# A change to a kernel

A Trainium2 kernel in raw Bass. Each change is traced through the code before it is run; then its result is given, and at the end why.

## The inputs

From the reference program:

~~~python
D_MODEL = 1024
BATCH = 1
SEQ = 2048
DEPTH = 2
DEC_BATCH = 8
DEC_SEQ = 16
PAST_LEN = 128
CHUNK = 64
N_PAST_CHUNKS = 8
PAST_BAND = N_PAST_CHUNKS * CHUNK
BAND = (N_PAST_CHUNKS + 1) * CHUNK
MIX_WIDTH = 3 * D_MODEL // 4
X_WIDTH = D_MODEL // 4
D_INNER = MIX_WIDTH + X_WIDTH
HD_A = 64
H_A = MIX_WIDTH // HD_A
REL_CLIP = 128
DK_B = 128
DV_B = 128
H_B = MIX_WIDTH // DK_B
H_X = 4
HD_X = X_WIDTH // H_X
N_MEM = 256
N_MIXERS = 2
N_A = (DEPTH + 1) // 2
N_B = DEPTH // 2
D_PROJ = 3 * MIX_WIDTH + X_WIDTH + D_INNER
EPS = 1e-6
NEG = -1e30
F32 = jnp.float32
kernel_name = 'hybrid_streaming_encoder_step'
_drawn_inputs = setup_inputs
def setup_inputs(seed: int = 0) -> dict:
    key = jax.random.key(seed)
    ks = jax.random.split(key, 18)
    band_len = min(PAST_BAND, PAST_LEN)
    def nrm(k, shape, s=1.0):
        return s * jax.random.normal(k, shape, F32)
    return {
        'x_prompt': nrm(ks[0], (BATCH, SEQ, D_MODEL)),
        'x_sample': nrm(ks[1], (DEC_BATCH, DEC_SEQ, D_MODEL)),
        'cache_a_k': nrm(ks[2], (N_A, DEC_BATCH, band_len, H_A, HD_A)),
        'cache_a_v': nrm(ks[3], (N_A, DEC_BATCH, band_len, H_A, HD_A)),
        'state_b': nrm(ks[4], (N_B, DEC_BATCH, H_B, DK_B, DV_B), 0.3),
        'cache_mem_k': nrm(ks[5], (DEPTH, DEC_BATCH, N_MEM, H_X, HD_X)),
        'cache_mem_v': nrm(ks[6], (DEPTH, DEC_BATCH, N_MEM, H_X, HD_X)),
        'mem_prompt': nrm(ks[7], (BATCH, N_MEM, D_MODEL)),
        'ln_g': 1.0 + nrm(ks[8], (DEPTH, D_MODEL), 0.02),
        'w_in': nrm(ks[9], (DEPTH, D_MODEL, D_PROJ), D_MODEL ** -0.5),
        'w_out': nrm(ks[10], (DEPTH, D_INNER, D_MODEL), D_INNER ** -0.5),
        'rel_bias_table': nrm(ks[11], (N_A, H_A, 2 * REL_CLIP + 1), 0.5),
        'lower_bounds': nrm(ks[12], (N_B, MIX_WIDTH)),
        'hgrn_norm_g': 1.0 + nrm(ks[13], (N_B, MIX_WIDTH), 0.02),
        'mem_norm_g': 1.0 + nrm(ks[14], (DEPTH, D_MODEL), 0.02),
        'w_mem_kv': nrm(ks[15], (DEPTH, D_MODEL, 2 * X_WIDTH), D_MODEL ** -0.5),
        'final_g': 1.0 + nrm(ks[16], (D_MODEL,), 0.02),
    }
def setup_inputs(seed=0):
    import zlib
    import numpy as np
    out = dict(_drawn_inputs(seed))
    spreads = {}
    factors = {'hgrn_norm_g': 6.024, 'mem_norm_g': 2.773, 'final_g': 2.858}
    for name, (base, spread) in spreads.items():
        noise = np.random.default_rng([zlib.crc32(name.encode()), seed]).standard_normal(out[name].shape)
        drawn = base * np.exp(spread * noise) if base else spread * noise
        out[name] = __import__('jax').numpy.asarray(drawn.astype(out[name].dtype))
    for name, factor in factors.items():
        out[name] = (out[name] * factor).astype(out[name].dtype)
    return out
~~~

## The kernel

This version passes the check below. Parts that the changes do not touch are left out, as marked.

~~~python
from contextlib import ExitStack
import concourse.bass as bass
from concourse import mybir
F32 = mybir.dt.float32
F32R = mybir.dt.float32r
U32 = mybir.dt.uint32
ALU = mybir.AluOpType
ACT = mybir.ActivationFunctionType
AX_X = mybir.AxisListType.X
P = 128
D = 1024
KD = D // P
# ... lines 13 to 17 left out
MIX = 768
MG = MIX // P
HA, HD = 12, 64
HX = 4
NMEM = 256
# ... lines 23 to 25 left out
BAND = 640
# ... lines 27 to 52 left out
def wait(eng, sem, value):
    if not (isinstance(value, int) and value <= 0):
        eng.wait_ge(sem, value)
# ... lines 56 to 67 left out
class Semaphores:
# ... lines 69 to 72 left out
    def __call__(self, name):
        self.held.append(self.ctx.enter_context(self.nc.semaphore(name)))
        return self.held[-1]
    def software(self, name):
        return self._software.enter_context(self.nc.semaphore(name))
# ... lines 78 to 87 left out
        first = [n for n in numbers if n - 1 not in numbers]
# ... lines 89 to 94 left out
        for out, src in self.loads:
            sp.dma_start(out, src).then_inc(self.sem, 16)
    def wait(self, eng):
        eng.wait_ge(self.sem, 16 * len(self.loads))
# ... lines 99 to 109 left out
class Early:
    COUNT, TILES = 5, [TS, 0, 1, 2, 3]
# ... lines 112 to 114 left out
        self.first = Ahead(sem, "pj1_first0")
        self.first.buf = sb_far("pj1_wraw0", [P, KD, 2 * P])
        self.first.loads = [(self.first.buf[:], w_in[1].rearrange("(k p) (c n) -> c p k n", p=P, n=2 * P)[ORDER[0]])]
# ... lines 118 to 141 left out
class Opening:
    RING = 5
# ... lines 144 to 150 left out
        self.vring = sb("pb_v", [P, self.RING, MIX])
        self.raw = [sb(f"pb_raw{i}", [P, KD, P])[:] for i in range(2)]
        self.q = sb("pb_q0", [P, MG, P])
        self.xq = sb("pb_xq0", [P, 2, P])
# ... lines 155 to 171 left out
        for part, at in ((half, 511), (new, 639)):
# ... lines 173 to 181 left out
        for at, to, src, done in ((0, self.raw[0], part(mk, 0, 0), self.s_raw[0]), (1, self.raw[1], part(mk, 0, 1), self.s_raw[0]),
                                  (2, self.vspare[:, 0], part(mv, 0, 0), self.s_val[0]),
                                  (3, self.vspare[:, 1], part(mv, 0, 1), self.s_val[0]),
                                  (4, self.late[0], part(mk, 1, 0), self.s_raw[1]), (5, self.late[1], part(mk, 1, 1), self.s_raw[1]),
                                  (6, self.vspare[:, 2], part(mv, 1, 0), self.s_val[1]),
                                  (7, self.q[:], cols(GQ, MG), self.s_ldq), (8, self.xq[:], cols(GX, 2), self.s_ldq),
# ... lines 188 to 196 left out
        self.ins = sb("sm_in", [P, 4, MIX])
# ... lines 198 to 200 left out
        self.xq = sb("sm_xq", [P, 2, P])
# ... lines 202 to 219 left out
    def step(self, nc, dve, i):
        m, two = 1 << (i - 1), self.two
        if i == 1:
            dve.wait_ge(self.s_q1, 1)
        else:
            dve.wait_ge(self.s_st, i - 1)
            dve.wait_ge(self.s_ca, i - 1)
        n = MIX // (2 * m)
        tot = two(self.tm[m], 1)
        nc.vector.tensor_tensor(two(self.qm[2 * m], m)[:, :, 1], two(self.qm[m], m)[:, :, 1],
                                tot[:, :, 0].to_broadcast([P, n, m]), ALU.mult)
        nc.vector.tensor_tensor(two(self.km[2 * m], m)[:, :, 0], two(self.km[m], m)[:, :, 0],
                                tot[:, :, 1].to_broadcast([P, n, m]), ALU.mult)
        nc.vector.tensor_tensor(self.tm[2 * m].unsqueeze(2), tot[:, :, 0], tot[:, :, 1], ALU.mult).then_inc(self.s_st, 1)
    def carry(self, nc, act, i):
        m, two = 1 << (i - 1), self.two
# ... lines 236 to 242 left out
class Halves:
# ... lines 244 to 251 left out
    def slot(self, i, sb, shadowed):
# ... lines 253 to 292 left out
class Terms:
# ... lines 294 to 296 left out
    ON_DVE, ON_POOL = (0, 1, 3), (5, 6)
# ... lines 298 to 301 left out
        self.raw, self.first = [], []
# ... lines 303 to 340 left out
    def add(self, nc, eng, step):
# ... lines 342 to 347 left out
        on, done = (nc.vector, self.s_dve) if j in self.ON_DVE else (nc.gpsimd, self.s_pool)
# ... lines 349 to 370 left out
        elif j in self.PLAIN:
# ... lines 372 to 399 left out
def hybrid_encoder(nc, x_prompt, x_sample, cache_a_k, cache_a_v, state_b, cache_mem_k, cache_mem_v, mem_prompt,
# ... lines 401 to 404 left out
    with top, nc.allow_non_contiguous_dma(reason="channel vectors onto partitions, and the small bias table"):
        def dram(name, shape):
            return nc.dram_tensor(name, shape, F32, kind="Internal").ap()
        def sb_in(ctx):
            return lambda name, shape, dt=F32: ctx.enter_context(nc.sbuf_tensor(name, shape, dt))
        def sb_far_in(ctx):
            return lambda name, shape, dt=F32: ctx.enter_context(nc.sbuf_tensor(name, shape, dt, side="right"))
        def ps_in(ctx):
            return lambda name, shape, dt=F32: ctx.enter_context(nc.psum_tensor(name, shape, dt))
# ... lines 414 to 507 left out
def begin(nc, sem, sb_in, ps_in, v, x, w, x_of, keep):
# ... lines 509 to 511 left out
    RING, PIECES, PER = 5, 8, 2
# ... lines 513 to 530 left out
        at = max(0, 2 * (s - 1))
# ... lines 532 to 535 left out
    with ExitStack() as ctx:
        sb, ps = sb_in(ctx), ps_in(ctx)
# ... lines 538 to 545 left out
        TP = [[ps(f"bg_tp{i}{h}", [P, 512]) for h in range(2)] for i in range(2)]
        KV = [ps(f"bg_kv{i}", [P, 512]) for i in range(4)]
        with nc.Block() as block:
            @block.sync
            def _(sp):
                def load(s):
                    if s >= RING:
                        sp.wait_ge(s_tp, 2 * (s - RING) + 2)
                    if is_mem(s):
                        t = mem_rows(s)
                        src = v["mem_prompt"][0, t * P:(t + 1) * P]
                    else:
                        src = x_of(order[s])
# ... lines 559 to 775 left out
def project(nc, l, sem, ps_in, v, x, w, x_of, proj, keep, room, early, samp, opening):
    ident, g_ln, neg_half = v["ident"], v["g_ln"], v["neg_half"]
    ALL, TILES = PASSES * STEPS, 4 * (PASSES - 1)
# ... lines 779 to 793 left out
        at = (i - 1) % 2 * P + (SHALF if i < 3 else 0)
# ... lines 795 to 815 left out
    with ExitStack() as ctx:
        ps = ps_in(ctx)
# ... lines 818 to 831 left out
        TP = ps(f"pj{l}_tp", [P, 512])
        SPACE = [B76[:, 0], B76[:, 1], B1[:], B52[:, 1], B4[:], B52[:, 0], TP[:], B3[:]]
        BANK = [B1[:], B52[:, 1], B4[:], B52[:, 0], B3[:], B76[:, 1], B76[:, 0]]
# ... lines 835 to 853 left out
        with nc.Block() as block:
# ... lines 855 to 972 left out
            def _(act):
                def copy(step):
                    q, j = divmod(step, TERMS)
                    n = x.width(q // WPAIRS)
                    act.wait_ge(s_mm, step + 1)
                    if j == 0:
                        if q >= NOUT:
                            act.wait_ge(s_st[q % NOUT], stored(q - NOUT))
                        nc.scalar.copy(halves(q, 0, 0, "both"), twice(BANK[0][:, 0:n], n)).then_inc(s_cp, 1)
                    else:
                        row, h = (1, 0) if j == 1 else (0, 1)
                        nc.scalar.copy(half(q, row, h), BANK[j][:, 0:n]).then_inc(s_cp, 1)
# ... lines 985 to 1060 left out
            def _(dve):
                def combine(step):
# ... lines 1063 to 1065 left out
                    if j == 2:
                        dve.wait_ge(s_cp, 3 * q + 2)
                        to, what, op = halves(q, 0, 0, "down"), twice(BANK[2][:, 0:n], n), ALU.add
                    if j == 3:
                        dve.wait_ge(s_cp, 3 * q + 3)
                        dve.wait_ge(s_cb, 4 * q + 1)
                        to, what, op = halves(q, 0, 0, "both"), B52[:, :, 0:n], ALU.subtract
                    if j == 4:
                        dve.wait_ge(s_cb, 4 * q + 2)
                        to, what, op = halves(q, 0, 1, "down"), twice(BANK[4][:, 0:n], n), ALU.add
                    if j == 6:
                        dve.wait_ge(s_cb, 4 * q + 3)
                        to, what, op = halves(q, 0, 0, "both"), B76[:, :, 0:n], ALU.add
# ... lines 1079 to 1247 left out
        self.xq = sb("hg_xq", [P, 2, P])
# ... lines 1249 to 1259 left out
        for buf, src in ((self.q, self.cols(proj, GQ, MG, t)), (self.f, self.cols(proj, GK, MG, t)), (self.k, self.cols(kgate, 0, MG, t))):
# ... lines 1261 to 1265 left out
def sample_mix(nc, sem, sb_in, sb_far_in, ps_in, v, o_s, woh, wol, wor, samp, ahead):
# ... lines 1267 to 1275 left out
    s_ti, s_ia, s_tk, s_ka, s_kt, s_ke = (sem(f"sm_{n}") for n in ("ti", "ia", "tk", "ka", "kt", "ke"))
    s_sc, s_mn, s_exp, s_xt, s_xp, s_pv = (sem(f"sm_{n}") for n in ("sc", "mn", "exp", "xt", "xp", "pv"))
    s_qz, s_kz, s_o, s_kv, s_dec, s_new = (sem(f"sm_{n}") for n in ("qz", "kz", "o", "kv", "dec", "new"))
    s_sq, s_ms, s_rs, s_rx, s_wh, s_wl, s_wlp = (sem(f"sm_{n}") for n in ("sq", "ms", "rs", "rx", "wh", "wl", "wlp"))
    with ExitStack() as ctx:
        sb, ps = sb_in(ctx), ps_in(ctx)
# ... lines 1282 to 1286 left out
        raw, xq = samp.raw, samp.xq
# ... lines 1288 to 1296 left out
        mn, tot, rx = (sb(f"sm_{n}", [P, HX]) for n in ("mn", "tot", "rx"))
        qz = [sb(f"sm_qz{i}", [P, SB * P]) for i in range(2)]
        seen = sb("sm_se", [P, HX, 512])
        se = [seen[:, u] for u in range(HX)]
# ... lines 1301 to 1304 left out
        X = [XA[:, 512 * i:512 * (i + 1)] for i in range(4)]
        TP = [ps(f"sm_TP{i}", [P, 512]) for i in range(2)]
# ... lines 1307 to 1317 left out
        with nc.Block() as block:
# ... lines 1319 to 1376 left out
            def _(pe):
# ... lines 1378 to 1391 left out
                def six(src, s_done):
                    for c in range(2):
                        for h, hs, at in heads_of(c):
                            ins = nc.tensor.transpose(TP[c][:, at], src[:, hs], ident[:])
                    ins.then_inc(s_done, 1)
# ... lines 1397 to 1408 left out
                def scores(u):
                    if u == 0:
                        pe.wait_ge(s_lx, 16)
                        pe.wait_ge(s_ke, SB)
                        pe.wait_ge(s_cp, 2 * (LEVELS - 1))
                    if u == 2:
                        pe.wait_ge(s_cp, 2 * LEVELS)
                    g, po = u // 2, HD * (u % 2)
                    for qd in range(QUADS):
                        rows = slice(QR * qd, QR * (qd + 1))
                        ins = nc.tensor.matmul(score_bank(u)[rows, :], xq[po:po + HD, g, rows],
                                               kT[qd // 2][po:po + HD, g, 512 * (qd % 2):512 * (qd % 2 + 1)], start=True, stop=True)
                    ins.then_inc(s_sc, 1)
# ... lines 1422 to 1502 left out
            def _(dve):
# ... lines 1504 to 1559 left out
                for h in range(MG):
                    if h + 2 < MG:
                        spread_queries(h + 2)
                    if h == MG - 1:
                        dve.wait_ge(s_sq, MG)
                        nc.vector.tensor_scalar(ms[:], ssq[:], 1.0 / P, EPS, ALU.mult, ALU.add).then_inc(s_ms, 1)
                        dve.wait_ge(s_exp, HX)
# ... lines 1567 to 1583 left out
            def _(act):
                def keys_copy(b):
                    act.wait_ge(s_kt, b + 1)
                    nc.scalar.copy(kT[b // 4][:, :, 2 * P * (b % 4):2 * P * (b % 4 + 1)], TP[b % 2][:].rearrange("p (g n) -> p g n", g=2)).then_inc(s_ke, 1)
                def six_copy(dst, s_turned, s_done):
                    act.wait_ge(s_turned, 1)
                    for c in range(2):
                        nc.scalar.copy(dst[:, 384 * c:384 * c + 384], TP[c][:, 0:384]).then_inc(s_done, 1)
                def exp(u):
                    act.wait_ge(s_mn, u + 1)
                    nc.scalar.activation(se[u][:], se[u][:], ACT.Exp, bias=mn[:, u:u + 1], scale=-1.0,
                                         accum_out=tot[:, u:u + 1]).then_inc(s_exp, 1)
                def probs(u):
                    act.wait_ge(s_xt, u + 1)
                    nc.scalar.copy(pt[u][:], TP[u % 2][:]).then_inc(s_xp, 1)
# ... lines 1599 to 1609 left out
                def weights_high(r):
                    k = ROWS[r]
                    act.wait_ge(s_lw[r], 16)
                    act.wait_ge(s_sc, HX)
# ... lines 1614 to 1638 left out
def prompt_band(nc, l, sem, sb_in, sb_far_in, ps_in, v, early, opening):
    ident, proj, mem_kT, mem_v, seqmask = (v[n] for n in ("ident", "proj", "mem_kT", "mem_v", "seqmask"))
    PAIRS, RING, LOW = KD, Opening.RING, 3
    TILES = NT + 1
    U_ALL = TILES * PAIRS
# ... lines 1644 to 1646 left out
    s_sc, s_min, s_exp, s_rs, s_tp, s_eva, s_evd, s_pv, s_gr = (
        sem(f"pb_{n}") for n in ("sc", "min", "exp", "rs", "tp", "eva", "evd", "pv", "gr"))
    s_tv, s_va, s_vd, s_y, s_yh, s_yl, s_op, s_xadd, s_bias, s_rb = (
        sem(f"pb_{n}") for n in ("tv", "va", "vd", "y", "yh", "yl", "op", "xadd", "bias", "rb"))
    s_kt, s_kea, s_ked, s_tk, s_tka, s_tkd, s_off, s_wl, s_wh = (
        sem(f"pb_{n}") for n in ("kt", "kea", "ked", "tk", "tka", "tkd", "off", "wl", "wh"))
    s_ldk, s_ldx = ([sem(f"pb_{n}{i}") for i in range(2)] for n in ("ldk", "ldx"))
    s_ldq, s_ldv, s_ldg = ([first, sem(f"pb_{n}1")] for n, first in (("ldq", opening.s_ldq), ("ldv", opening.s_ldv), ("ldg", opening.s_ldg)))
    s_raw = opening.s_raw + [sem(f"pb_raw{i}") for i in range(3, PAIRS)]
    s_val = opening.s_val + [sem(f"pb_val{i}") for i in range(3, PAIRS)]
# ... lines 1657 to 1661 left out
    with ExitStack() as ctx:
        sb, ps = sb_in(ctx), ps_in(ctx)
# ... lines 1664 to 1676 left out
        kring = sb("pb_k", [P, MG, RING * P])
        sb("pb_held", [P, opening.HELD])
        vring, tT = opening.vring, opening.vT
        q = [opening.q, sb("pb_q1", [P, MG, P])]
        xq = [opening.xq, sb("pb_xq1", [P, 2, P])]
        gt = [opening.gate, sb("pb_gate1", [P, KD, P])]
        xt = [sb(f"pb_x{i}", [P, D]) for i in range(2)]
        se = [[sb(f"pb_se{i}{h}", [P, BAND]) for h in range(2)] for i in range(2)]
        pt = [[sb(f"pb_pt{i}{h}", [P, BAND + (P if h else 8)]) for h in range(2)] for i in range(2)]
        mn = sb("pb_mn", [P, 4])
# ... lines 1687 to 1690 left out
        rb = [sb(f"pb_rb{i}", [P, P]) for i in range(2)]
        yh = [sb("pb_yh0", [P, KD, P], F32R), yh1]
# ... lines 1693 to 1700 stand in the diff
        kspare = kring[:, 4:6, P:RING * P].rearrange("p g (b n) -> p g b n", n=P)
        own, late = opening.raw, opening.late
        offs = xt[1][:, 0:512]
        KEYS = [own, late, [opening.k2], [own[0]], [late[0]], [vspare[:, 0]], [own[0]], [late[0]]]
        VALS = [[vspare[:, 0], vspare[:, 1]], [vspare[:, 2], kspare], [opening.v2], [own[1]], [late[1]], [vspare[:, 1]],
                [vspare[:, 2]], [own[1]]]
        TURN = [OP[:], SC[0][:, 512:1024], SC[1][:, 512:1024]]
        def turned_half(p):
            at = P + p % 2 * 2 * P
            return slice(at, at + 2 * P)
        def keys_of(p, qd):
            if p == 0:
                return kring[:, qd, P:RING * P]
            return wspare[:, qd] if p == 1 else kring[:, qd, turned_half(p)]
# ... lines 1715 to 1718 left out
        def is_cross(T, p):
            return T > 0 and p >= MG
        def group_of(T, p):
            return p if T else (p - XP) % KD
        def tiles_of(T, p):
            if T == 0:
                return 4 if p < XP else 3
            return min(T, RING) if p < MG else NMEM // P
        def low_of(n):
            return min(LOW, (n + 1) // 2)
        def step(u):
            return divmod(u, PAIRS)
# ... lines 1731 to 1734 left out
        def rounds_before(p):
            return sum(rounds(i) for i in range(p))
# ... lines 1737 to 1747 stand in the diff
        with nc.Block() as block:
            @block.sync
            def _(sp):
# ... lines 1751 to 1753 left out
                def load_queries(T):
                    sp.dma_start(q[T % 2][:], cols(GQ, MG, T)).then_inc(s_ldq[T % 2], 16)
                    sp.dma_start(xq[T % 2][:], cols(GX, 2, T)).then_inc(s_ldq[T % 2], 16)
                def load_keys(T):
                    slot = T % RING
                    sp.dma_start(kring[:, :, slot * P:(slot + 1) * P], cols(GK, MG, T)).then_inc(s_ldk[T % 2], 16)
                def load_values(T):
                    wait(sp, s_tv, T)
                    sp.dma_start(tT[:], cols(GV, MG, T)).then_inc(s_ldv[T % 2], 16)
# ... lines 1763 to 1768 left out
                def cached(bufs, src, g, s_in):
# ... lines 1770 to 1789 left out
                def store_values(T):
                    sp.wait_ge(s_va, T + 1)
                    sp.wait_ge(s_vd, T + 1)
# ... lines 1793 to 1797 left out
                    sp.dma_start(out, vring[:, T % RING]).then_inc(s_vo, 16)
# ... lines 1799 to 1827 left out
                sp.wait_ge(s_sc, 2 * (PAIRS - 1))
# ... lines 1829 to 1837 left out
                for T in range(2, TILES):
                    sp.wait_ge(s_sc, 2 * PAIRS * (T - 1))
                    load_queries(T)
                    load_values(T)
                    if T > RING:
                        sp.wait_ge(s_sc, 2 * (PAIRS * (T - 1) + MG))
                    load_keys(T)
                    if T == 2:
                        sp.wait_ge(s_min, 2 * PAIRS)
# ... lines 1847 to 1851 left out
                sp.wait_ge(s_min, 2 * (PAIRS * NT + MG))
# ... lines 1853 to 1867 left out
            def _(pool):
# ... lines 1869 to 1871 left out
                def spread(u):
# ... lines 1873 to 1875 left out
                    nc.gpsimd.tensor_copy(rb[u % 2][:].rearrange("p (h n) -> p h n", n=HD),
                                          rs[:, at:at + 2].unsqueeze(2).to_broadcast([P, 2, HD])).then_inc(s_rb, 1)
                for u in range(U_ALL):
# ... lines 1879 to 1883 left out
                    pool.wait_ge(s_evd, 2 * u + 2)
# ... lines 1885 to 1901 left out
            def _(pe):
                def keys_turn(p, r):
# ... lines 1904 to 1908 left out
                    for i in range(4):
                        j = 4 * r + i
                        src = KEYS[p][j // 8][:, j % 8]
                        ins = nc.tensor.transpose(TURN[n % 3][:, i * P:(i + 1) * P], src, ident[:])
                    ins.then_inc(s_kt, 1)
                def scores_sample(u, p):
                    done = rounds_before(p + 1)
                    pe.wait_ge(s_kea, (done + 1) // 2)
                    pe.wait_ge(s_ked, done // 2)
                    wait(pe, s_min, 2 * u)
                    for qd in range(QUADS):
                        rows = slice(QR * qd, QR * (qd + 1))
                        for h in range(2):
                            po = HD * h
                            if p < XP:
                                ins = nc.tensor.matmul(SC[h][rows, 0:512], xq[0][po:po + HD, p, rows], keys_of(p, qd)[po:po + HD],
                                                       start=True, stop=True)
                                if qd == QUADS - 1:
                                    ins.then_inc(s_sc, 1)
                            else:
                                nc.tensor.matmul(SC[h][rows, 0:2 * P], q[0][po:po + HD, p - XP, rows], keys_of(p, qd)[po:po + HD],
                                                 start=True, stop=True)
                    if p >= XP:
                        if p == XP:
                            pe.wait_ge(s_ldk[0], 16)
                        for h in range(2):
                            po = HD * h
                            nc.tensor.matmul(SC[h][:, 2 * P:3 * P], q[0][po:po + HD, p - XP], kring[po:po + HD, p - XP, 0:P],
                                             start=True, stop=True).then_inc(s_sc, 1)
                def scores(u):
                    T, p = step(u)
                    if p == 0:
                        pe.wait_ge(s_ldq[T % 2], 32 * (T // 2 + 1))
                        if T:
                            pe.wait_ge(s_ldk[T % 2], 16 * (T // 2 + 1))
# ... lines 1944 to 1979 stand in the diff
                    low = low_of(n)
# ... lines 1981 to 1994 stand in the diff
                    if T == 0 and p == MG + 1 and h == 0:
                        pe.wait_ge(s_va, 2)
                        pe.wait_ge(s_vd, 2)
                    for i in range(n):
# ... lines 1999 to 2004 stand in the diff
                def values_sample(p):
                    pt_of = pt[p % 2]
                    slot = p % 4 * P
                    pe.wait_ge(s_val[p], 16 * (len(VALS[p]) + (1 if p == 1 else 0)))
                    if p >= XP:
                        for h in range(2):
                            c = (p - XP) * P + h * HD
                            nc.tensor.matmul(OB[HD * h:HD * h + HD, slot:slot + P], vring[:, 0, c:c + HD], pt_of[h][:, 2 * P:3 * P],
                                             start=True, stop=False)
                    n = 4 if p < XP else 2
                    for qd in range(QUADS):
                        at = qd * QR
                        for i in range(n):
                            if p < XP:
                                j = (2 * qd + i // 2) * 2 + i % 2
                                if p == 1 and j >= 8:
                                    src = kspare[:, (j - 8) // 4, (j - 8) % 4]
                                else:
                                    src = VALS[p][j // 8][:, j % 8]
                            else:
                                src = VALS[p][0][:, 2 * qd + i]
                            for h in range(2):
                                ins = nc.tensor.matmul(OB[HD * h:HD * h + HD, slot + at:slot + at + QR], src[:, h * HD:(h + 1) * HD],
# ... lines 2028 to 2031 left out
                def values(u):
                    T, p = step(u)
                    n = tiles_of(T, p)
                    pe.wait_ge(s_eva, 2 * u + 2)
                    pe.wait_ge(s_evd, 2 * u + 2)
# ... lines 2037 to 2041 left out
                    slot = slice(p % 4 * P, (p % 4 + 1) * P)
                    for i in range(n):
                        for h in range(2):
                            rows = slice(HD * h, HD * h + HD)
                            if is_cross(T, p):
                                c = 2 * (p - MG) + h
                                val = mem_v[:, l, i, c * HD:(c + 1) * HD]
                            else:
                                val = vring[:, (T + 1 - n + i) % RING, (2 * p + h) * HD:(2 * p + h + 1) * HD]
# ... lines 2051 to 2057 stand in the diff
                    return ins
                def turn_values(T):
# ... lines 2060 to 2066 stand in the diff
                        pe.wait_ge(s_ldk[0], 16)
                        pe.wait_ge(s_va, 1)
                        pe.wait_ge(s_vd, 1)
                    else:
                        pe.wait_ge(s_eva, 2 * U_ALL)
# ... lines 2072 to 2078 stand in the diff
                        half, k = divmod(c, KD)
                        if part == 0 and k == 0:
                            wait(pe, s_xadd, 2 * job + half)
# ... lines 2082 to 2087 left out
                        cs = slice(half * 512, half * 512 + 512)
# ... lines 2089 to 2097 left out
                scores(0)
# ... lines 2099 to 2103 left out
                for p in range(PAIRS):
                    turn(p, 0)
                    if 0 < p < PAIRS - 2:
                        keys_turn(p + 2, 0)
                    scores(p + 1)
                    turn(p, 1)
                    if p + 2 < PAIRS:
# ... lines 2111 to 2114 left out
                scores(PAIRS + 1)
                for u in range(PAIRS, U_ALL, 2):
# ... lines 2117 to 2123 left out
                    if p == MG and T < NT:
                        turn_values(T + 1)
                    turn(u + 1, 1)
# ... lines 2127 to 2136 stand in the diff
            @block.vector
            def _(dve):
                def low_min(u, h):
                    T, p = step(u)
                    at = 2 * (u % 2) + h
# ... lines 2142 to 2148 stand in the diff
                    elif T == 0:
                        if p == XP and h == 0:
                            dve.wait_ge(s_sb, 32 * SB)
                        add = bias[:, 2 * (p - XP) + h, 0:SWIDE]
                    else:
# ... lines 2154 to 2160 stand in the diff
                    dve.wait_ge(s_exp, 2 * u + 2)
                    nc.vector.reciprocal(rs[:, at:at + 2], tot[:, at:at + 2]).then_inc(s_rs, 1)
                def high(u, h):
                    T, p = step(u)
                    n = tiles_of(T, p)
# ... lines 2166 to 2174 left out
                    ins.then_inc(s_evd, 1)
                def keys_high(p, r):
# ... lines 2177 to 2180 left out
                    else:
                        dve.wait_ge(s_sc, 2 * (p - 1))
                        ins = nc.vector.tensor_copy(kring[:, 2 * r:2 * r + 2, turned_half(p)],
                                                    TURN[n % 3].rearrange("p (a n) -> p a n", a=2))
                    ins.then_inc(s_ked, 1)
                def values_high(T):
# ... lines 2187 to 2193 stand in the diff
                def weights_low(i):
                    k = FIRST[i]
# ... lines 2196 to 2210 left out
                def add(job, half):
                    dve.wait_ge(s_op, 2 * job + half + 1)
                    dve.wait_ge(s_ldx[job % 2], 16 * (job // 2 + 1))
                    cs = slice(half * 512, half * 512 + 512)
# ... lines 2215 to 2222 left out
                low_min(0, 0)
                low_min(0, 1)
# ... lines 2225 to 2227 left out
                for p in range(PAIRS):
                    high(p, 0)
                    inverse(p)
                    if p == 4:
                        low_part(0, 0)
                    low_min(p + 1, 0)
                    high(p, 1)
                    low_min(p + 1, 1)
                    if p + 2 < PAIRS:
                        keys_high(p + 2, 1)
                    if chunk_of(p - 1) is not None:
                        weights_low(chunk_of(p - 1))
                    if p % 4 == 3:
                        dve.wait_ge(s_pv, p + 1)
                        dve.wait_ge(s_gr, p + 1)
# ... lines 2243 to 2256 stand in the diff
                    if p == MG and T < NT:
                        values_high(T + 1)
                    if u == PAIRS:
                        weights_low(6)
                    high(u + 1, 1)
                    if p % 4 == 0:
                        low_part(T - 1 if p == 0 else T, 1 - p // 4)
# ... lines 2264 to 2271 stand in the diff
                        dve.wait_ge(s_pv, u + 2)
                        dve.wait_ge(s_gr, u + 2)
# ... lines 2274 to 2287 left out
            def _(act):
                def exp(u, h):
                    T, p = step(u)
                    at = 2 * (u % 2) + h
                    act.wait_ge(s_min, 2 * u + h + 1)
# ... lines 2293 to 2299 stand in the diff
                    T, p = step(u)
                    at = low_of(tiles_of(T, p)) * P
                    act.wait_ge(s_tp, 2 * u + h + 1)
                    nc.scalar.copy(pt[u % 2][h][:, 0:at], turned_to(u, h)[:, 0:at]).then_inc(s_eva, 1)
                def keys_low(p, r):
                    n = rounds_before(p) + r
                    act.wait_ge(s_kt, n + 1)
                    if p < XP:
                        ins = nc.scalar.copy(keys_of(p, r), TURN[n % 3])
                    else:
                        act.wait_ge(s_sc, 2 * (p - 1))
                        ins = nc.scalar.copy(kring[:, 2 * r:2 * r + 2, turned_half(p)], TURN[n % 3].rearrange("p (a n) -> p a n", a=2))
                    ins.then_inc(s_kea, 1)
                def values_low(T):
# ... lines 2314 to 2320 stand in the diff
                        act.wait_ge(s_gr, U_ALL)
                    nc.scalar.copy(dst[:, 0:384], TP[:, 0:384]).then_inc(s_tka, 1)
                def weights_high(i):
                    k = FIRST[i]
                    act.wait_ge(s_w[k], 16)
                    nc.scalar.copy(woh[:, k], wraw[:, k]).then_inc(s_wh, 1)
                def y_high(job, b):
# ... lines 2328 to 2333 left out
                    nc.scalar.copy(yh[job % 2][:, 4 * b:4 * b + 4].rearrange("p k n -> p (k n)"), y_of(y, job, b)
# ... lines 2335 to 2340 left out
                exp(0, 0)
                values_low(0)
                exp(0, 1)
                keys_out_low(0, staged)
                for p in range(PAIRS):
                    low(p, 0)
                    if p + 2 < PAIRS:
# ... lines 2348 to 2351 left out
                    exp(p + 1, 0)
                    if p == MG:
                        values_low(1)
# ... lines 2355 to 2366 stand in the diff
                    if p % 4 == 0:
                        y_high(T - 1 if p == 0 else T, 1 - p // 4)
                    if p == MG and T < NT:
                        values_low(T + 1)
                    low(u + 1, 1)
# ... lines 2372 to 2379 stand in the diff
                    keys_out_low(i + 1, pt[i][1][:] if i < 2 else q[i - 2][:].rearrange("p g n -> p (g n)"))
                early.square(nc, act, 4)
        return s_stx
def prompt_hgrn(nc, l, sem, sb_in, ps_in, v, o_s, woh, wol, wor, ahead):
# ... lines 2384 to 2393 left out
    s_tv, s_ia, s_id, s_kn, s_kna, s_knd, s_kv, s_state = (
# ... lines 2395 to 2398 left out
    s_xs, s_mn, s_exp, s_inv, s_rb, s_xt, s_xa, s_xd, s_pv, s_gm = (
        sem(f"hg_{n}") for n in ("xs", "mn", "exp", "inv", "rb", "xt", "xa", "xd", "pv", "gm"))
    with ExitStack() as ctx:
        sb, ps = sb_in(ctx), ps_in(ctx)
        q, f, k, tT, gt, xq, masks = ahead.q, ahead.f, ahead.k, ahead.vT, ahead.gate, ahead.xq, ahead.own
# ... lines 2404 to 2413 left out
        se = sb("hg_se", [P, HX * NMEM])
        pt = sb("hg_pt", [P, HX * NMEM])
        mn, tot, rs = (sb(f"hg_{n}", [P, HX]) for n in ("mn", "tot", "rs"))
# ... lines 2417 to 2425 left out
        SC = [ps(f"hg_SC{i}", [P, 512]) for i in range(3)]
        TP = ps("hg_TP", [P, 1024])
# ... lines 2428 to 2453 left out
        with nc.Block() as block:
            @block.sync
            def _(sp):
                def load_values(t):
                    wait(sp, s_tv, t)
# ... lines 2459 to 2491 left out
            def _(pool):
# ... lines 2493 to 2501 left out
                def spread(t):
                    pool.wait_ge(s_inv, t + 1)
                    wait(pool, s_kn, 2 * t)
                    nc.gpsimd.tensor_copy(rb[:], rs[:].unsqueeze(2).to_broadcast([P, HX, HD])).then_inc(s_rb, 1)
# ... lines 2506 to 2541 left out
            def _(pe):
                def claim(t, what):
                    n = place_of[t, what]
                    if n >= 3:
                        t0, before = owner[n - 3]
                        if isinstance(before, tuple):
# ... lines 2548 to 2550 left out
                            else:
                                pe.wait_ge(s_exp, HX * t0 + 2 * (c + 1))
# ... lines 2553 to 2608 left out
                def project(job, first, last):
                    for c in range(first, last):
                        half, s = divmod(c, KD)
                        to = sum_of(job, half)
# ... lines 2613 to 2625 left out
                def cross_scores(t):
                    pe.wait_ge(s_ldq, 16 * (t + 1))
                    sc = [claim(t, ("x", c)) for c in range(2)]
                    for g in range(2):
                        for c in range(2):
                            po = HD * c
# ... lines 2632 to 2732 left out
            def _(dve):
# ... lines 2734 to 2789 left out
                def step(t, i):
                    m = 1 << (i - 1)
                    if i == 1:
                        dve.wait_ge(s_q1, t + 1)
                        wait(dve, s_ca, STEPS * t)
                    else:
                        dve.wait_ge(s_st, STEPS * t + i - 1)
                        dve.wait_ge(s_ca, STEPS * t + i - 1)
                    n = MIX // (2 * m)
                    tot_m = two(tm[m], 1)
                    nc.vector.tensor_tensor(two(qm[2 * m], m)[:, :, 1], two(qm[m], m)[:, :, 1],
                                            tot_m[:, :, 0].to_broadcast([P, n, m]), ALU.mult)
                    nc.vector.tensor_tensor(two(km[2 * m], m)[:, :, 0], two(km[m], m)[:, :, 0],
                                            tot_m[:, :, 1].to_broadcast([P, n, m]), ALU.mult)
                    nc.vector.tensor_tensor(tm[2 * m][:].unsqueeze(2), tot_m[:, :, 0], tot_m[:, :, 1], ALU.mult).then_inc(s_st, 1)
# ... lines 2805 to 2823 left out
                def inverse(t):
                    dve.wait_ge(s_exp, HX * t + HX)
                    nc.vector.reciprocal(rs[:], tot[:]).then_inc(s_inv, 1)
# ... lines 2827 to 2901 left out
            def _(act):
# ... lines 2903 to 2929 left out
                def exp(t, c):
                    act.wait_ge(s_mn, 2 * t + c + 1)
                    wait(act, s_inv, t)
                    for g in range(2):
                        h = 2 * g + c
                        nc.scalar.activation(se[:, h * NMEM:(h + 1) * NMEM], SC[bank(t, ("x", c))][:, g * NMEM:(g + 1) * NMEM], ACT.Exp,
                                             bias=mn[:, h:h + 1], scale=-1.0, accum_out=tot[:, h:h + 1]).then_inc(s_exp, 1)
# ... lines 2937 to 3000 left out
def kernel(**inputs):
# ... lines 3002 to 3007 left out
    for name in _INS:
        a = _np.ascontiguousarray(inputs[name])
        arrays[f"in_{name}_dram"] = a
        args.append(nc.dram_tensor(f"in_{name}_dram", a.shape, _mybir.dt.from_np(a.dtype), kind="ExternalInput").ap())
    for i, shape in enumerate(_OUTS):
        args.append(nc.dram_tensor(f"out_{i}_dram", shape, F32, kind="ExternalOutput").ap())
# ... lines 3014 to 3016 left out
~~~

## The check

Each version is built for the chip and then run in the instruction-level simulator with its race detector on. The run must end, and the outputs must be finite and agree with the reference within bounds. A version can fail by a data race, a semaphore race, a deadlock, NaN or inf, wrong values, a read of memory that it has not written, or a refusal by the build. The simulator fills memory that was never written with NaN and refuses most reads of bytes that still belong to an earlier tile.

## Change 1, to the kernel above

~~~diff
--- before.py
+++ after.py
@@ -1693,8 +1693,8 @@
         with ExitStack() as over:
             y = [sb_in(over)("pb_y0", [P, KD, P]), y1]
         yl = [sb("pb_yl0", [P, KD, P], F32R), yl1]
-        SC = [ps(f"pb_SC{h}", [P, 1024]) for h in range(2)]
-        TP = ps("pb_TP", [P, 1024])
+        six = ps("pb_SCTP", [P, 3, 1024])
+        SC, TP = [six[:, 0], six[:, 1]], six[:, 2]
         OB = ps("pb_OB", [P, 512])
         OP = ps("pb_OP", [P, 512])
         vspare = opening.vspare
@@ -1737,11 +1737,17 @@
         def gate_loads(job):
             return 16 * (job // 2 + 1) + (16 if job % 2 == 0 else 0)
         def turned_to(u, h):
-            return TP if u < PAIRS or u % 2 == h else SC[u % 2]
+            return TP if u < PAIRS or u % 2 and h else SC[h]
         def y_of(store, job, b):
             return store[job % 2][:, 4 * b:4 * b + 4].rearrange("p k n -> p (k n)")
-        def cross_at(p):
-            return slice(512 * (p - MG), 512 * (p - MG) + NMEM)
+        FROM = [[0, 1536], [896, 2432]]
+        def deferred(u):
+            return u % 2 == 0 and u > PAIRS and not is_cross(*step(u))
+        def scores_at(u, h, first, count):
+            if u < PAIRS:
+                return SC[h][:, first * P:(first + count) * P]
+            at = FROM[u % 2][h] + first * P
+            return six[:].rearrange("p a n -> p (a n)")[:, at:at + count * P]
         def chunk_of(u):
             return u - 2 if 2 <= u < 2 + KD else None
         staged = gt[1][:, 0:MG].rearrange("p g n -> p (g n)")
@@ -1944,36 +1950,36 @@
                     if T == 0:
                         scores_sample(u, p)
                         return
-                    if u % 2 == 0 and u > PAIRS:
-                        pe.wait_ge(s_eva, 2 * u - 1)
-                        pe.wait_ge(s_evd, 2 * u - 1)
+                    if u == PAIRS:
+                        pe.wait_ge(s_min, 2 * u)
+                    elif u > PAIRS + 1:
+                        pe.wait_ge(s_eva, 2 * u - 1 - u % 2)
+                        pe.wait_ge(s_evd, 2 * u - 1 - u % 2)
                         if p == 0:
                             pe.wait_ge(s_va, T + 1)
                             pe.wait_ge(s_vd, T + 1)
-                    if p == 0:
-                        pe.wait_ge(s_exp, 2 * u)
-                    elif p <= MG:
-                        pe.wait_ge(s_min, 2 * u)
                     if is_cross(T, p):
                         for h in range(2):
                             po = HD * h
-                            nc.tensor.matmul(SC[h][:, cross_at(p)], xq[T % 2][po:po + HD, p - MG],
+                            nc.tensor.matmul(scores_at(u, h, u % 2, NMEM // P), xq[T % 2][po:po + HD, p - MG],
                                              mem_kT[po:po + HD, l, p - MG], start=True, stop=True).then_inc(s_sc, 1)
                         return
-                    n, at, pieces = tiles_of(T, p), 0, []
-                    oldest = T + 1 - n
+                    n = tiles_of(T, p)
+                    at, edge = 0, 1 if u % 2 else 4
                     while at < n:
-                        slot = (oldest + at) % RING
-                        size = min(2, n - at, RING - slot, 4 - at if at < 4 else 2)
-                        pieces.append((at, size, slot))
-                        at += size
-                    for i, (at, size, slot) in enumerate(pieces):
+                        slot = (T + 1 - n + at) % RING
+                        size = min(2, n - at, RING - slot, edge - at if at < edge else 2)
+                        if u % 2 == 0 and u > PAIRS and at == edge:
+                            pe.wait_ge(s_eva, 2 * u)
+                            pe.wait_ge(s_evd, 2 * u)
                         for h in range(2):
                             po = HD * h
-                            ins = nc.tensor.matmul(SC[h][:, at * P:(at + size) * P], q[T % 2][po:po + HD, p],
+                            ins = nc.tensor.matmul(scores_at(u, h, at, size), q[T % 2][po:po + HD, p],
                                                    kring[po:po + HD, p, slot * P:(slot + size) * P], start=True, stop=True)
-                            if i == len(pieces) - 1:
-                                ins.then_inc(s_sc, 1)
+                            done = (at == 0 and deferred(u - 1)) + (at + size == n and not deferred(u))
+                            if done:
+                                ins.then_inc(s_sc, done)
+                        at += size
                 def turn(u, h):
                     T, p = step(u)
                     n = tiles_of(T, p)
@@ -1981,14 +1987,14 @@
                     done = 2 * u + h
                     to = turned_to(u, h)
                     pe.wait_ge(s_exp, done + 1)
-                    if h:
-                        pe.wait_ge(s_rb, u + 1)
-                    if to is not TP:
-                        pe.wait_ge(s_exp if is_cross(T, p | 1) else s_min, 2 * (u | 1) + u % 2 + 1)
-                    else:
-                        free = done if T == 0 or h == 0 else done - 2
-                        wait(pe, s_eva, free)
-                        wait(pe, s_evd, free)
+                    if T == 0:
+                        wait(pe, s_eva, done)
+                        wait(pe, s_evd, done)
+                    elif u % 2 == 0:
+                        pe.wait_ge(s_exp if is_cross(T, p) else s_min, 2 * u + 3)
+                    elif h == 0 and u % 2:
+                        pe.wait_ge(s_eva, 2 * u - 1)
+                        pe.wait_ge(s_evd, 2 * u - 1)
                     if u == 0 and h == 0:
                         pe.wait_ge(s_tka, 1)
                         pe.wait_ge(s_tkd, 1)
@@ -1999,6 +2005,7 @@
                         at = i * P if i < low else 512 + (i - low) * P
                         ins = nc.tensor.transpose(to[:, at:at + P], se[u % 2][h][:, i * P:(i + 1) * P], ident[:])
                     if h:
+                        pe.wait_ge(s_rb, u + 1)
                         at = 512 + (n - low) * P
                         ins = nc.tensor.transpose(to[:, at:at + P], rb[u % 2][:], ident[:])
                     ins.then_inc(s_tp, 1)
@@ -2051,7 +2058,7 @@
                             ins = nc.tensor.matmul(OB[rows, slot], val, pt[u % 2][h][:, i * P:(i + 1) * P],
                                                    start=(i == 0), stop=(i == n - 1))
                     ins.then_inc(s_pv, 1)
-                def six(to, src):
+                def turn_six(to, src):
                     for g in range(MG):
                         at = (g % 3) * P + 512 * (g // 3)
                         ins = nc.tensor.transpose(to[:, at:at + P], src(g), ident[:])
@@ -2060,7 +2067,7 @@
                     pe.wait_ge(s_ldv[T % 2], 16 * (T // 2 + 1))
                     wait(pe, s_eva, 2 * (PAIRS * (T - 1) + MG + 1))
                     wait(pe, s_evd, 2 * (PAIRS * (T - 1) + MG + 1))
-                    six(TP if T < 2 else SC[0], lambda g: tT[:, g]).then_inc(s_tv, 1)
+                    turn_six(TP if T < 2 else SC[1], lambda g: tT[:, g]).then_inc(s_tv, 1)
                 def turn_keys(n, T):
                     slot = T % RING
                     if n == 0:
@@ -2072,7 +2079,7 @@
                         pe.wait_ge(s_evd, 2 * U_ALL)
                         pe.wait_ge(s_tka, n)
                         pe.wait_ge(s_tkd, n)
-                    six(TP, lambda g: kring[:, g, slot * P:(slot + 1) * P]).then_inc(s_tk, 1)
+                    turn_six(TP, lambda g: kring[:, g, slot * P:(slot + 1) * P]).then_inc(s_tk, 1)
                 def project(job, first, last):
                     for n in range(first, last):
                         c, part = divmod(n, 3)
@@ -2127,10 +2134,9 @@
                     project(T - 1, 6 * p + 9, 6 * p + 12)
                     if u + 2 < U_ALL:
                         scores(u + 2)
+                        scores(u + 3)
                     values(u)
                     values(u + 1)
-                    if u + 3 < U_ALL:
-                        scores(u + 3)
                 for i in range(4):
                     turn_keys(i + 1, NT - 3 + i)
                     project(NT, 12 * i, 12 * i + 12)
@@ -2142,7 +2148,7 @@
                     dve.wait_ge(s_sc, 2 * u + h + 1)
                     n = tiles_of(T, p)
                     if is_cross(T, p):
-                        nc.vector.tensor_reduce(mn[:, at:at + 1], SC[h][:, cross_at(p)], AX_X, ALU.min).then_inc(s_min, 1)
+                        nc.vector.tensor_reduce(mn[:, at:at + 1], scores_at(u, h, u % 2, n), AX_X, ALU.min).then_inc(s_min, 1)
                         return
                     if sampled_cross(T, p):
                         add = offs
@@ -2154,7 +2160,7 @@
                         if p == 0 and h == 0 and T <= 2:
                             dve.wait_ge(s_bias, T)
                         add = bias[:, 2 * p + h, (RING - n) * P:]
-                    nc.vector.tensor_tensor_reduce(se[u % 2][h][:, 0:n * P], SC[h][:, 0:n * P], add, 1.0, 3e38, ALU.add, ALU.min,
+                    nc.vector.tensor_tensor_reduce(se[u % 2][h][:, 0:n * P], scores_at(u, h, 0, n), add, 1.0, 3e38, ALU.add, ALU.min,
                                                    mn[:, at:at + 1]).then_inc(s_min, 1)
                 def inverse(u):
                     at = 2 * (u % 2)
@@ -2187,7 +2193,7 @@
                     dve.wait_ge(s_tv, T + 1)
                     if T == RING:
                         dve.wait_ge(s_vo, 16)
-                    nc.vector.tensor_copy(vring[:, T % RING, 384:MIX], (TP if T < 2 else SC[0])[:, 512:896]).then_inc(s_vd, 1)
+                    nc.vector.tensor_copy(vring[:, T % RING, 384:MIX], (TP if T < 2 else SC[1])[:, 512:896]).then_inc(s_vd, 1)
                 def keys_out_high(n, dst):
                     dve.wait_ge(s_tk, n + 1)
                     nc.vector.tensor_copy(dst[:, 384:MIX], TP[:, 512:896]).then_inc(s_tkd, 1)
@@ -2243,14 +2249,14 @@
                         gate(0, p // 4)
                     if p == MG:
                         values_high(1)
+                low_min(PAIRS + 1, 0)
+                low_min(PAIRS + 1, 1)
+                inverse(PAIRS)
                 for u in range(PAIRS, U_ALL, 2):
                     T, p = step(u)
-                    inverse(u)
-                    low_min(u + 1, 0)
                     high(u, 0)
-                    low_min(u + 1, 1)
+                    inverse(u + 1)
                     high(u, 1)
-                    inverse(u + 1)
                     if u == PAIRS:
                         weights_low(5)
                     high(u + 1, 0)
@@ -2264,8 +2270,10 @@
                     else:
                         add(T - 1, p // 4)
                     if u + 2 < U_ALL:
-                        low_min(u + 2, 0)
-                        low_min(u + 2, 1)
+                        for v in (u + 2, u + 3):
+                            low_min(v, 0)
+                            low_min(v, 1)
+                        inverse(u + 2)
                     if u == PAIRS:
                         weights_low(7)
                     if p % 4 == 2:
@@ -2293,7 +2301,7 @@
                     if u >= 2:
                         act.wait_ge(s_rs, u - 1)
                     n = tiles_of(T, p) * P
-                    src = SC[h][:, cross_at(p)] if is_cross(T, p) else se[u % 2][h][:, 0:n]
+                    src = scores_at(u, h, u % 2, NMEM // P) if is_cross(T, p) else se[u % 2][h][:, 0:n]
                     nc.scalar.activation(se[u % 2][h][:, 0:n], src, ACT.Exp, bias=mn[:, at:at + 1], scale=-1.0,
                                          accum_out=tot[:, at:at + 1]).then_inc(s_exp, 1)
                 def low(u, h):
@@ -2314,7 +2322,7 @@
                     act.wait_ge(s_tv, T + 1)
                     if T == RING:
                         act.wait_ge(s_vo, 16)
-                    nc.scalar.copy(vring[:, T % RING, 0:384], (TP if T < 2 else SC[0])[:, 0:384]).then_inc(s_va, 1)
+                    nc.scalar.copy(vring[:, T % RING, 0:384], (TP if T < 2 else SC[1])[:, 0:384]).then_inc(s_va, 1)
                 def keys_out_low(n, dst):
                     act.wait_ge(s_tk, n + 1)
                     if n:
@@ -2355,12 +2363,12 @@
                     exp(p + 1, 1)
                     if chunk_of(p) is not None:
                         weights_high(chunk_of(p))
+                exp(PAIRS + 1, 0)
+                exp(PAIRS + 1, 1)
                 for u in range(PAIRS, U_ALL, 2):
                     T, p = step(u)
                     low(u, 0)
-                    exp(u + 1, 0)
                     low(u, 1)
-                    exp(u + 1, 1)
                     if u == PAIRS:
                         weights_high(6)
                     low(u + 1, 0)
@@ -2372,8 +2380,9 @@
                     if u == PAIRS:
                         weights_high(7)
                     if u + 2 < U_ALL:
-                        exp(u + 2, 0)
-                        exp(u + 2, 1)
+                        for v in (u + 2, u + 3):
+                            exp(v, 0)
+                            exp(v, 1)
                 y_high(NT, 1)
                 for i in range(4):
                     early.square(nc, act, i)
~~~

### Trace

1. The hunks, in order.
   - PSUM: `SC[0]`, `SC[1]` and `TP` become slices of `six` [P, 3, 1024]. Numbering its banks 0 to 5, SC[0] is 0-1, SC[1] is 2-3 and TP is 4-5.
   - Helpers: `turned_to` changes; `cross_at` goes; `FROM`, `deferred` and `scores_at` come.
   - `scores`: new waits, new piece edges, and increments of `s_sc` by `done`.
   - `turn`: new waits for a free target, and `s_rb` waited later.
   - Value turns go to SC[1], and `six` the function becomes `turn_six`.
   - PE order: `scores(u+3)` comes before `values(u)`.
   - DVE and ACT order: both units' minima and exponentials run together, and `inverse` moves.

2. Space. `six` is 12 KiB per partition, the same as three tensors of 4 KiB. With OB and OP that makes 16 KiB, exactly eight banks, as before. The PE-local function is renamed, so the tensor name is not shadowed where `scores` runs.

3. Which banks do the scores take? Even u, n=5: h0 is 0..639 (banks 0, 1) and h1 is 1536..2175 (banks 3, 4). Odd u: h0 is 896..1535 (banks 1, 2) and h1 is 2432..3071 (banks 4, 5). With `edge` 4 for even and 1 for odd, pieces break at 512, 2048, 1024 and 2560, so no matmul crosses a bank. Cross units with `first` = u%2 take columns 0, 1536, 1024 and 2560: banks 0, 3, 2 and 5, one each.

4. Banks 1 and 4 hold tile 4 of an even unit and tile 0 of the odd one. Can DVE read the even unit while PE writes the odd one? `deferred(u)` withholds the even unit's increment until the odd unit's first piece. After its h0 piece (bank 1) `s_sc` is 2u+1 and `low_min(u,0)` reads 0-1. After its h1 piece (bank 4) it is 2u+2 and `low_min(u,1)` reads 3-4. The remaining pieces write only 2 and 5. No bank is shared.

5. Counts of `s_sc`. u=8 is not deferred: 16 to 18. u=9, n=1: 18 to 20. u=10 gives none. u=11, n=1: `done` is 1+1=2, so h0 gives 22 and h1 gives 24. `low_min(10,1)` wants 22, met while h1 of unit 11 may still run. It reads bank 3 only, written earlier, and h1 of unit 11 writes bank 4. `low_min(11,0)` wants 23, met by h1. At T=2, n=2, increments of one at each piece give 2u+2 and then 2u+4. Cross pairs are not deferred, and p=4,5 / 6,7 never mix kinds. The SP waits at 16(T-1) and 2(8(T-1)+6) land on ends of odd units, so `q` and `kring` are released after their last read.

6. Is an increment of 2 legal? The Trainium skill's overview says compute semaphores increment by 1. It shows no refusal of a larger amount, and the printed code has no other such case. This stays a risk of the builder that the code cannot settle.

7. Can `scores(9)`, which has no wait of its own, hit something? It writes bank 1 and bank 4. Bank 1 last held key turns, whose evacuation `scores_sample(7)` waited for through `s_kea` and `s_ked`. Bank 4 is TP, last written by `turn(7,1)`. The main loop's values start at 8, and DVE waits `s_pv` 8 in the first loop, so the values of unit 7 must precede `scores(9)`; their call is in left-out lines. `values` waits `s_eva` and `s_evd` at 16. `scores(8)` waits `s_min` 16, and T=0 exponentials read `se`, not PSUM. Both close.

8. Turn targets. Even u: h0 goes to 0-1 and h1 to 2-3, after `s_min` 2u+3 (`s_exp` for cross). That covers u h0 (0, 1), u h1 (3, part of 4) and u+1 h0 (1, 2). `low_min(u+1,1)` may still read 4-5, which is untouched. Odd u, h0 goes to 0-1 after `s_eva` and `s_evd` 2u-1, exactly the evacuation of `turn(u-1,0)`. Odd u, h1 goes to TP: `s_exp` 2u+2 follows `low_min(u,1)` for every kind, and for cross it is itself the PSUM reader.

9. Next scores. For u=10 the waits are 19, so SC[0] from `turn(9,0)` and SC[1] from `turn(8,1)` are evacuated; banks 0 and 3 are free while TP is still read. Tile 4 exists from T=5 and reaches bank 4 only after the extra wait at 2u, reached exactly at `at == 4`. The odd unit waits 2u-2, all four evacuations. At u=48 these are 95, then 96 at the edge and 96 for unit 49. The last pair, 134 and 135, follows the cross branch.

10. Value turns to SC[1]. For u=8T+6 the wait is 2(8T+7)=2u+2, so `turn(u,1)` is out, and cross h0 of u+1 in bank 2 was consumed under `s_exp` 2u+3. `scores(u+2)` at p=0 waits `s_va` and `s_vd` at its T+1, covering bank 3. Readers and writer all name SC[1] for T of 2 or more.

11. SBUF reuse. `low_min(u+2)` and `low_min(u+3)` write `se` after `high(u+1,1)`, hence after both turns read it. Their `mn` columns belonged to exp(u) and exp(u+1), finished before `inverse(u)` and `inverse(u+1)`. `exp(u+2)` waits `s_rs` u+1 and `exp(u+3)` u+2, guarding `tot`. `inverse(u+2)` writes `rs` after `high(u,1)`; that turn waited `s_rb` u+1, so both the spread's read of `rs` and the transpose of `rb` are finished. The moved `s_rb` wait still precedes the only read of `rb`. Against the reads by `values`, `pt` is safe because `turn(u+2)` follows `values(u+1)` on PE, and the skill's PSUM page says matmuls complete in program order.

12. Could the new order deadlock? PE reaches `scores(u+3)` needing evacuations through `low(u+1,1)` and `high(u+1,1)`, which precede the new minima. `inverse(u+2)` needs `exp(u+2,1)`, which needs `low_min(u+2,1)` and an `s_rs` already given. The `s_pv`/`s_gr` wait at p%4==2 comes after these, and PE issues values after scores. At the start, units 8 and 9 are fed before the loops; at the end nothing beyond U_ALL is awaited. No cycle appears.

13. Weighing. No data, bank or count fault was found. The riskiest access is the shared bank 1/4 write of the odd unit, closed by the deferred increment. What remains is the increment of 2 and the left-out lines before `scores(9)`. The forecast is a pass.

Verdict before the run: it passes the check (chance of passing: 80 in 100).

### Result

The version passed the check. It also gave the right result on a Trainium2 chip.

## Why change 1 passed

A near version failed with a data race:

~~~text
PsumBankConflict: PSUM bank conflict (core 0): PE WRITE(pb_SCTP) and the earlier PE WRITE(pb_SCTP) both use PSUM bank 1, partitions 0-31, and nothing orders them: the earlier instruction is PE instruction #5942 and engine PE is only synchronized with PE instructions through #5935. PSUM collision: two Tensor Engine matmuls from different row tiles (stationary operands at SBUF partitions 0 and 64, tiling mode 64x128) write the same PSUM bank quadrant (partitions 0-127 and 0-127) without ordering. The PE array runs different row tiles of one tiling mode concurrently; on trn2 this is NRT error 1004 (PSUM_COLLISION) at 4 or more fp32 columns per matmul and silently wrong sums at 1-2 columns.
[cut]
~~~

From that version to this one (the hunks that bear on the fault; 3 others are left out):

~~~diff
--- before.py
+++ after.py
@@ -1741,14 +1741,7 @@
         def y_of(store, job, b):
             return store[job % 2][:, 4 * b:4 * b + 4].rearrange("p k n -> p (k n)")
-        FROM = [[0, 640], [1536, 2176]]
-        def pieces_of(T, n, h):
-            found, at = [], 0
-            edge = 3 if h else 4
-            while at < n:
-                slot = (T + 1 - n + at) % RING
-                size = min(2, n - at, RING - slot, edge - at if at < edge else 2)
-                found.append((at, size, slot))
-                at += size
-            return [f for f in found if f[0] >= edge] + [f for f in found if f[0] < edge]
+        FROM = [[0, 1536], [896, 2432]]
+        def deferred(u):
+            return u % 2 == 0 and u > PAIRS and not is_cross(*step(u))
         def scores_at(u, h, first, count):
             if u < PAIRS:
@@ -1969,18 +1962,23 @@
                         for h in range(2):
                             po = HD * h
-                            nc.tensor.matmul(scores_at(u, h, 0, NMEM // P), xq[T % 2][po:po + HD, p - MG],
+                            nc.tensor.matmul(scores_at(u, h, u % 2, NMEM // P), xq[T % 2][po:po + HD, p - MG],
                                              mem_kT[po:po + HD, l, p - MG], start=True, stop=True).then_inc(s_sc, 1)
                         return
                     n = tiles_of(T, p)
-                    pieces, sent = [pieces_of(T, n, h) for h in range(2)], [0, 0]
-                    while pieces[0] or pieces[1]:
-                        h = int(not pieces[0] or bool(pieces[1]) and sent[1] < sent[0])
-                        at, size, slot = pieces[h].pop(0)
-                        po = HD * h
-                        ins = nc.tensor.matmul(scores_at(u, h, at, size), q[T % 2][po:po + HD, p],
-                                               kring[po:po + HD, p, slot * P:(slot + size) * P], start=True, stop=True)
-                        sent[h] += size
-                        if not pieces[h]:
-                            ins.then_inc(s_sc, 1)
+                    at, edge = 0, 1 if u % 2 else 4
+                    while at < n:
+                        slot = (T + 1 - n + at) % RING
+                        size = min(2, n - at, RING - slot, edge - at if at < edge else 2)
+                        if u % 2 == 0 and u > PAIRS and at == edge:
+                            pe.wait_ge(s_eva, 2 * u)
+                            pe.wait_ge(s_evd, 2 * u)
+                        for h in range(2):
+                            po = HD * h
+                            ins = nc.tensor.matmul(scores_at(u, h, at, size), q[T % 2][po:po + HD, p],
+                                                   kring[po:po + HD, p, slot * P:(slot + size) * P], start=True, stop=True)
+                            done = (at == 0 and deferred(u - 1)) + (at + size == n and not deferred(u))
+                            if done:
+                                ins.then_inc(s_sc, done)
+                        at += size
                 def turn(u, h):
                     T, p = step(u)
~~~

The easiest place to break is PSUM bank sharing between the two heads. Head 0's score matmuls read `kring[po:po + HD, ...]` from partition 0 and head 1's from partition 64, so they are different row tiles. The Trainium skill's PSUM page and the message give the rule: two such writes may not meet in one bank quadrant unordered.

In the near version `FROM = [[0, 640], [1536, 2176]]` packs both heads side by side. With five tiles, even head 0 puts tile 4 at columns 512 to 639 and head 1 puts tiles 0 to 2 at 640 to 1023, all in bank 1. Its `pieces_of` reordering spaced these writes but added no wait. That is likely the reported pair on bank 1; the message prints no source lines. Odd units would share bank 4 in the same way (not run).

Here `FROM = [[0, 1536], [896, 2432]]` keeps head 0 in banks 0 to 2 and head 1 in banks 3 to 5. Consecutive units then share bank 1 or bank 4 only within one head, hence one row tile.

That overlap creates a second risk, DVE reading the even unit while PE writes the odd one. `deferred(u)` holds back the even unit's `s_sc` increments until the odd unit's first piece is written.

The trace in hindsight. The forecast was right. Steps 3 and 4 carry most of it: step 3's bank lists are correct, and step 4 closes the DVE read against the PE write through `deferred`. The trace never asked whether two TensorE row tiles meet in a bank, which is what the near version failed on, although step 3's lists answer it. Step 13's riskiest access is real but is not that one. Step 7's claim that "the values of unit 7 must precede `scores(9)`" does not follow from a DVE wait on `s_pv`; it rests on left-out lines. The result settles step 6's doubt: the builder and this run accept `then_inc(s_sc, done)` with 2. The clean run found no race at `scores(9)`, without showing the hidden order.

To carry over. When score regions are repacked across PSUM banks, list for each matmul its bank, its tiling mode and the start partition of its stationary operand, and check that different row tiles of one tiling mode never share a bank quadrant without ordering, as well as checking readers against writers.
